# A change to a kernel

A Trainium2 kernel in raw Bass. Each change is traced through the code before it is run; then its result is given, and at the end why.

## The inputs

From the reference program:

~~~python
D_MODEL = 1024
BATCH = 1
SEQ = 1024
DEPTH = 1
N_META = 16
D_MIX = D_MODEL
LRU_WIDTH = D_MIX // 2
LRU_HEADS = 8
LRU_HEAD_DIM = LRU_WIDTH // LRU_HEADS
LRU_CONV = 4
LRU_C = 8.0
MLA_HEADS = 8
QK_NOPE = 64
QK_ROPE = 32
QK_DIM = QK_NOPE + QK_ROPE
V_DIM = (D_MIX - LRU_WIDTH) // MLA_HEADS
Q_LORA = 256
KV_LORA = 128
ROPE_THETA = 10000.0
Q_BLOCK = 128
D_FF = 2816
FFN_CONV = 3
EPS = 1e-6
NEG_INF = -1e30
IN_COLS = 2 * LRU_WIDTH + Q_LORA + KV_LORA + QK_ROPE
kernel_name = "hymba_rglru_mla_convglu_encoder"
_drawn_inputs = setup_inputs
def setup_inputs(seed: int = 0) -> dict:
    key = jax.random.key(seed)
    ks = jax.random.split(key, 32)
    f32 = jnp.float32
    def nrm(k, shape, fan_in):
        return jax.random.normal(k, shape, f32) * (fan_in ** -0.5)
    def gain(k, shape):
        return 1.0 + 0.02 * jax.random.normal(k, shape, f32)
    L = DEPTH
    a0 = jax.random.uniform(ks[10], (L, 2, LRU_WIDTH), f32, 0.9, 0.999)
    return {
        "x": jax.random.normal(ks[0], (BATCH, SEQ, D_MODEL), f32),
        "meta_tokens": jax.random.normal(ks[1], (N_META, D_MODEL), f32),
        "norm_mix_g": gain(ks[2], (L, D_MODEL)),
        "w_in": nrm(ks[3], (L, D_MODEL, IN_COLS), D_MODEL),
        "conv_lru_w": nrm(ks[4], (L, LRU_CONV, LRU_WIDTH), LRU_CONV),
        "conv_lru_b": 0.01 * jax.random.normal(ks[5], (L, LRU_WIDTH), f32),
        "lru_w_a": nrm(ks[6], (L, 2, LRU_HEADS, LRU_HEAD_DIM, LRU_HEAD_DIM), LRU_HEAD_DIM),
        "lru_b_a": 0.1 * jax.random.normal(ks[7], (L, 2, LRU_WIDTH), f32),
        "lru_w_x": nrm(ks[8], (L, 2, LRU_HEADS, LRU_HEAD_DIM, LRU_HEAD_DIM), LRU_HEAD_DIM),
        "lru_b_x": 0.1 * jax.random.normal(ks[9], (L, 2, LRU_WIDTH), f32),
        "lru_lambda": jnp.log(a0) - jnp.log1p(-a0),
        "lru_gate_g": gain(ks[11], (L, LRU_WIDTH)),
        "q_latent_g": gain(ks[12], (L, Q_LORA)),
        "w_uq": nrm(ks[13], (L, Q_LORA, MLA_HEADS * QK_DIM), Q_LORA),
        "kv_latent_g": gain(ks[14], (L, KV_LORA)),
        "w_ukv": nrm(ks[15], (L, KV_LORA, MLA_HEADS * (QK_NOPE + V_DIM)), KV_LORA),
        "q_norm_g": gain(ks[16], (L, QK_DIM)),
        "k_norm_g": gain(ks[17], (L, QK_DIM)),
        "mla_out_g": gain(ks[18], (L, MLA_HEADS * V_DIM)),
        "w_out": nrm(ks[19], (L, D_MIX, D_MODEL), D_MIX),
        "norm_ffn_g": gain(ks[20], (L, D_MODEL)),
        "w_ffn_up": nrm(ks[21], (L, D_MODEL, 2 * D_FF), D_MODEL),
        "conv_ffn_w": nrm(ks[22], (L, FFN_CONV, D_FF), FFN_CONV),
        "conv_ffn_b": 0.01 * jax.random.normal(ks[23], (L, D_FF), f32),
        "w_ffn_down": nrm(ks[24], (L, D_FF, D_MODEL), D_FF),
    }
def setup_inputs(seed=0):
    import zlib
    import numpy as np
    out = dict(_drawn_inputs(seed))
    spreads = {}
    factors = {'lru_b_a': 4.846,
     'lru_b_x': 3.138,
     'lru_gate_g': 5.191,
     'q_latent_g': 5.53,
     'kv_latent_g': 3.043,
     'q_norm_g': 5.045,
     'k_norm_g': 5.48,
     'mla_out_g': 5.512,
     'norm_ffn_g': 5.176,
     'conv_ffn_b': 8.0}
    for name, (base, spread) in spreads.items():
        noise = np.random.default_rng([zlib.crc32(name.encode()), seed]).standard_normal(out[name].shape)
        drawn = base * np.exp(spread * noise) if base else spread * noise
        out[name] = __import__('jax').numpy.asarray(drawn.astype(out[name].dtype))
    for name, factor in factors.items():
        out[name] = (out[name] * factor).astype(out[name].dtype)
    return out
~~~

## The kernel

This version passes the check below. Parts that the changes do not touch are left out, as marked.

~~~python
from contextlib import ExitStack
import numpy as np
import concourse.bass as bass
from concourse import mybir
F32 = mybir.dt.float32
F32R = mybir.dt.float32r
ACT = mybir.ActivationFunctionType
ALU = mybir.AluOpType
AX = mybir.AxisListType
P = 128
D = 1024
KD = D // P
META = 16
SEQ = 1024
T = META + SEQ
XT = SEQ // P
NT = XT + 1
# ... lines 18 to 21 left out
HEADS = 8
NOPE, ROPE = 64, 32
QK = NOPE + ROPE
VD = 64
# ... lines 26 to 44 left out
    def __call__(self, name, at, shape, dtype=F32, parts=P):
# ... lines 46 to 53 left out
def f32(ap):
    return ap.bitcast(F32)
# ... lines 56 to 75 left out
VW = 2 * VD + 2
# ... lines 77 to 80 left out
    at = M_SMALL
# ... lines 82 to 90 left out
def mix_phase(nc, place, con, yl, cq, kpe_fm, lat, psum, dram, sem):
    at = M_A
# ... lines 93 to 103 left out
    rb = place("rb", at, (T,)); at += T
# ... lines 105 to 109 left out
    xt = [place(f"xt{b}", at + T * b, (T,)) for b in range(4)]
# ... lines 111 to 125 left out
    for kind, f in order:
# ... lines 127 to 147 left out
        kind, f = tiles[n]
        eng.wait_ge(sem["unit_done"], at_unit[(kind, f, 2)] + 1)
    with nc.Block() as block:
        @block.sync
        def _(sp):
# ... lines 153 to 175 left out
            sp.dma_start(gw_raw, dram["gate_w"]).then_inc(sem["gw_in"], 16)
            for n, name in enumerate(["ident", "gqk", "rope_c", "rope_s"]):
                sp.dma_start(con[name], dram[name]).then_inc(sem["con_in"], 16)
# ... lines 179 to 181 left out
            sp.dma_start(lat["uq_raw"], dram["w_uq"].rearrange("(k p) n -> p k n", p=P)).then_inc(sem["uq_in"], 16)
            sp.dma_start(lat["ukv_raw"], dram["w_ukv"]).then_inc(sem["ukv_in"], 16)
        @block.gpsimd
        def _(pool):
            link = chain(pool, sem["pool_link"])
            nc.gpsimd.memset(con["ones"], 1.0).then_inc(sem["ones"], 1)
            nc.gpsimd.memset(xpad[:, 0:2], 0.0).then_inc(sem["pads"], 1)
            nc.gpsimd.memset(xpad[:, T + 2:T + 3], 0.0).then_inc(sem["pads"], 1)
            def low_w(n):
# ... lines 191 to 194 left out
                nc.gpsimd.tensor_tensor(w_l[n % 2][:, :, 0:cols], w_raw[n % 2][:, :, 0:cols],
                                        f32(w_h[n % 2][:, :, 0:cols]), ALU.subtract).then_inc(sem["w_split"], 1)
            def low_xc(f):
                pool.wait_ge(sem["xc_hi"], f + 1)
                nc.gpsimd.tensor_tensor(xc_l, xc[f % 2], f32(xc_h), ALU.subtract).then_inc(sem["xc_lo"], 1)
# ... lines 200 to 213 left out
            nc.gpsimd.tensor_tensor(gw_l, gw_raw, f32(gw_h), ALU.subtract).then_inc(sem["gw_split"], 1)
# ... lines 215 to 233 left out
        def _(act):
# ... lines 235 to 243 left out
            for k in range(KD):
                act.wait_ge(sem["xt_in"][k % 4], 16 * (k // 4 + 1))
                nc.scalar.activation(xn_h[:, k, :], xt[k % 4], ACT.Copy, scale=col("mix_g", k)).then_inc(sem["x_hi"], 1)
                if k >= 2:
                    act.wait_ge(sem["x_acc"], k - 1)
                nc.scalar.activation(sq[k % 2], xt[k % 4], ACT.Square).then_inc(sem["x_sq"], 1)
# ... lines 250 to 254 left out
            nc.scalar.activation(con["lam_t"][:, 1, :], con["lam_t"][:, 0, :], ACT.Exp, scale=-1.0).then_inc(sem["lam_e"], 1)
            act.wait_ge(sem["gw_in"], 16)
            nc.scalar.activation(gw_h, gw_raw, ACT.Copy).then_inc(sem["gw_hi"], 1)
            for c, (c0, cn) in enumerate(CH):
                act.wait_ge(sem["unit_read_dve"], dve_reads.index(("s", 0, c)) + 1)
                nc.scalar.activation(rb[:, c0:c0 + cn], rb[:, c0:c0 + cn], ACT.Sqrt).then_inc(sem["std"], 1)
                if c >= 1:
                    high_w(c + 1)
            def high_xc(f):
# ... lines 264 to 267 left out
                nc.scalar.activation(xc_h, xc[f % 2], ACT.Copy).then_inc(sem["xc_hi"], 1)
            high_xc(0)
            high_w(4)
            for f in range(LF):
# ... lines 272 to 275 left out
                for d in range(2):
                    if f:
                        act.wait_ge(sem["scanned"], 2 * (f - 1) + d + 1)
                    for w, out in ((0, A[d]), (1, X[d])):
                        hb = con["hb"][:, 4 * f + 2 * d + w:4 * f + 2 * d + w + 1]
                        for c, (c0, cn) in enumerate(CH):
                            wait_unit(act, ("G", f, d, w, c))
                            nc.scalar.activation(out[:, c0:c0 + cn], bank(("G", f, d, w, c))[:, 0:cn], ACT.Tanh,
                                                 bias=hb, scale=0.5).then_inc(sem["unit_read_act"], 1)
                act.wait_ge(sem["unit_read_act"], 12 * (f + 1))
                p4, n4 = ([con[name][:, 2 * f + d:2 * f + d + 1] for d in range(2)] for name in ("sp4", "sp4n"))
                for d in range(2):
                    nc.scalar.activation(W[d], A[d], ACT.Tanh, bias=p4[d], scale=p4[d]).then_inc(sem["w_tanh"], 1)
                for d in range(2):
                    act.wait_ge(sem["w_tanh"], 2 * f + d + 1)
                    nc.scalar.activation(A[d], A[d], ACT.Exp, bias=n4[d], scale=n4[d]).then_inc(sem["a_ready"], 1)
# ... lines 292 to 301 left out
            for k in range(2):
                act.wait_ge(sem["unit_read_dve"], dve_reads.index(("c", k, 2)) + 1)
                nc.scalar.activation(lat["c_h"][:, k, :], cq[:, k, :], ACT.Copy, scale=col("q_g", k)).then_inc(sem["c_hi"], 1)
            act.wait_ge(sem["unit_done"], at_unit[("G", LF - 1, 1, 1, 2)] + 1)
            act.wait_ge(sem["uq_in"], 16)
            nc.scalar.activation(lat["uq_h"], lat["uq_raw"], ACT.Copy).then_inc(sem["uq_hi"], 1)
            act.wait_ge(sem["ukv_in"], 16)
            nc.scalar.activation(lat["ukv_h"], lat["ukv_raw"], ACT.Copy).then_inc(sem["ukv_hi"], 1)
        @block.vector
        def _(dve):
            link = chain(dve, sem["dve_link"])
            dve.wait_ge(sem["par_in"], 16)
            for k in range(KD):
# ... lines 315 to 318 left out
                if k == 0:
                    dve.wait_ge(sem["w_hi"], 2)
                    nc.vector.tensor_tensor(w_l[1], w_raw[1], f32(w_h[1]), ALU.subtract).then_inc(sem["w1_split"], 1)
# ... lines 322 to 327 left out
            def softplus():
# ... lines 329 to 346 left out
                nc.vector.tensor_scalar(con["sp4n"], s, -LRU_C / 2, None, ALU.mult).then_inc(sem["lam_done"], 1)
# ... lines 348 to 437 left out
            nc.vector.tensor_tensor(lat["uq_l"], lat["uq_raw"], f32(lat["uq_h"]), ALU.subtract).then_inc(sem["uq_lo"], 1)
# ... lines 439 to 443 left out
        def _(pe):
# ... lines 445 to 465 left out
            def squares(c):
                pe.wait_ge(sem["ones"], 1)
# ... lines 468 to 491 left out
    at = M_2
# ... lines 493 to 499 left out
    at = M_CH
# ... lines 501 to 506 left out
def qkv_phase(nc, place, con, cq, kpe_fm, lat, qk, v, bank, sem):
# ... lines 508 to 510 left out
    at = lat["csq_at"]
# ... lines 512 to 514 left out
    at = lat["end"]
# ... lines 516 to 523 left out
    par, ident, ones, stat = con["par"], con["ident"], con["ones"], con["stat"]
# ... lines 525 to 539 left out
    with nc.Block() as block:
        @block.gpsimd
        def _(pool):
            g = con["gqk"][:, :, NOPE:QK].unsqueeze(1).broadcast_to((P, NT, 2, ROPE))
            cs = con["rope_c"].unsqueeze(2).broadcast_to((P, NT, 2, ROPE))
            sn = con["rope_s"].unsqueeze(2).broadcast_to((P, NT, 2, ROPE))
            pool.wait_ge(sem["con_in"], 64)
            nc.gpsimd.tensor_tensor(cg, cs, g, ALU.mult).then_inc(sem["tables"], 1)
# ... lines 548 to 553 left out
            nc.gpsimd.memset(f32(ones_of_v), 1.0).then_inc(sem["v_ones"], 1)
            pool.wait_ge(sem["v_ones"], 1)
            pool.wait_ge(sem["st_mm"], 2)
            for i in range(NT):
                n, _ = token_rows(i)
                pool.wait_ge(sem["v_hi"], i + 1)
                vt = v[0:n, i, :].rearrange("p (h d) -> p h d", h=HEADS)
# ... lines 561 to 564 left out
                if i:
                    pool.wait_ge(sem["rope_done"], i)
# ... lines 567 to 577 left out
        def _(act):
            nc.scalar.activation(csq[:, 2, :], cq[:, 2, :], ACT.Square).then_inc(sem["csq_act"], 1)
            g = par[:, COLS["kv_g"]:COLS["kv_g"] + 1]
            nc.scalar.activation(c_h[:, 2, :], cq[:, 2, :], ACT.Copy, scale=g).then_inc(sem["c_hi"], 1)
            def latent_std(p):
# ... lines 583 to 587 left out
                for n, ts in PARTS[p]:
                    nc.scalar.activation(psq[0:n, ts], st[0:n, ts, 16:16 + ROPE], ACT.Square).then_inc(sem["pe_sq"], 1)
# ... lines 590 to 594 left out
            for i in range(NT):
# ... lines 596 to 598 left out
                if i == 0:
                    act.wait_ge(sem["ukv_lo"], 1)
                for b in range(2):
                    act.wait_ge(sem["q_mm"], 2 * i + b + 1)
                    nc.scalar.activation(q_sb[i % 2][0:n, b * NQ // 2:(b + 1) * NQ // 2], q_ps(i, b)[0:n], ACT.Copy)\
                      .then_inc(sem["q_read"], 1)
# ... lines 605 to 609 left out
                act.wait_ge(sem["q_read"], 2 * i + 2)
# ... lines 611 to 623 left out
                nc.scalar.activation(kvs[i % 2][0:n].rearrange("p h d -> p (h d)"), kv_ps(i)[0:n], ACT.Copy,
                                     scale=r_kv[0:n, i:i + 1]).then_inc(sem["kvs"], 1)
                act.wait_ge(sem["kvs"], i + 1)
                nc.scalar.activation(ksq[0:n], kvs[i % 2][0:n, :, 0:NOPE], ACT.Square).then_inc(sem["squares"], 1)
                vt = v[0:n, i, :].rearrange("p (h d) -> p h d", h=HEADS)
                nc.scalar.activation(vt[:, :, VD:2 * VD], kvs[i % 2][0:n, :, NOPE:], ACT.Copy).then_inc(sem["v_hi"], 1)
            head_std(NT - 1)
        @block.vector
        def _(dve):
# ... lines 633 to 635 left out
            nc.vector.tensor_tensor(ukv_l, ukv_raw, f32(ukv_h), ALU.subtract).then_inc(sem["ukv_lo"], 1)
            dve.wait_ge(sem["c_hi"], 3)
            nc.vector.scalar_tensor_tensor(out=c_l[:, 2, :], in0=cq[:, 2, :], scalar=g, in1=f32(c_h[:, 2, :]),
                                           op0=ALU.mult, op1=ALU.subtract).then_inc(sem["c_lo"], 1)
# ... lines 640 to 647 left out
            def latent_rstd(p):
                done = sum(len(PARTS[j]) for j in range(p + 1))
                dve.wait_ge(sem["kv_std"], done)
                for n, ts in PARTS[p]:
                    nc.vector.reciprocal(r_kv[0:n, ts], r_kv[0:n, ts]).then_inc(sem["kv_rstd"], 1)
                dve.wait_ge(sem["pe_sq"], done)
# ... lines 654 to 676 left out
            def rope_sum(i):
# ... lines 678 to 680 left out
                nc.vector.tensor_tensor(x, ra[0:n], rp[0:n], ALU.add).then_inc(sem["rope_done"], 1)
# ... lines 682 to 706 left out
        def _(pe):
# ... lines 708 to 718 left out
            for i in range(NT):
                n, _ = token_rows(i)
                for b in range(2):
                    if i:
                        pe.wait_ge(sem["q_read"], 2 * (i - 1) + b + 1)
# ... lines 724 to 728 left out
                if i == 0:
                    pe.wait_ge(sem["csq_act"], 1)
# ... lines 731 to 733 left out
                    pe.wait_ge(sem["ukv_lo"], 1)
# ... lines 735 to 739 left out
                    ins = split_products(nc, kv_ps(i)[0:n, cols], c_h[:, 2, tok(i)], c_l[:, 2, tok(i)],
                                         ukv_h[:, cols], ukv_l[:, cols], True, True)
                ins.then_inc(sem["kv_mm"], 1)
# ... lines 743 to 748 stand in the diff
    q_l = [place(f"q_l{b}", at + T * b, (T,), F32R, QK) for b in range(2)]; at += 2 * T
    k_h = [place(f"k_h{b}", at + T * b, (T,), F32R, QK + 1) for b in range(2)]; at += 2 * T
    k_l = [place(f"k_l{b}", at + T * b, (T,), F32R, QK) for b in range(2)]; at += 2 * T
# ... lines 752 to 762 stand in the diff
    r_row = place("r_row", at, (P,), F32R, XT); at += P
    x_one = place("x_one", M_2 + 2 * T, (T,))[QK:QK + 2]
    x_all = place("x_all", M_2 + 4 * T + 2 * T, (T,))[QK:QK + NX]
    x_row = place("x_row", M_2 + 2 * T, (T,), parts=NX)
# ... lines 767 to 774 stand in the diff
    PREPARE = {0: ("tq0", "tq1", "", "tk0"), 1: ("", "tk1", "", "a0"), 2: ("a1", "", "a2", ""), 3: ("a3", "a4", "a5", "tm"),
# ... lines 776 to 787 stand in the diff
                        assert places[i] is None
                        places[i] = (kind, head)
        return places
    steps = [(h, s) for h in range(-1, HEADS + 1) for s in range(SLOTS)]
    jobs = [j for h, s in steps for j in side_jobs(h, s) if j]
# ... lines 793 to 799 stand in the diff
    def before(j):
        n = number[j]
        if n < first:
            return jobs[n - 6:n - 5] if n >= 6 else []
        return jobs[n - 2:n - 1] if n > first else jobs[n - 2:n]
    def hi_upto(j):
        return sum(HIGH.get(i[0], 0) for i in jobs[:number[j]])
    def wait_read(eng, j):
        same = [i for i in jobs[:number[j] + 1] if (i[0] in BY_ACT) == (j[0] in BY_ACT)]
        eng.wait_ge(sem["side_read_act" if j[0] in BY_ACT else "side_read_dve"], len(same))
    gain = {w: con["par"][0:QK, COLS["qk_g"] + i:COLS["qk_g"] + i + 1] for i, w in enumerate("qk")}
    def low(out, x, g, high):
        return nc.vector.scalar_tensor_tensor(out=out, in0=x, scalar=g, in1=f32(high), op0=ALU.mult, op1=ALU.subtract)
    def lows(g):
        return 2 * (g + 1)
    def half_of(h):
        return slice(VD * (h % 2), VD * (h % 2) + VD)
    def y_of(h):
        return ym[half_of(h), h // 2, 0:SEQ]
    def rows(g):
        return P if g % SLOTS < XT else META
    G = HEADS * SLOTS
# ... lines 822 to 842 stand in the diff
            def settle(ins):
                sets[0] += 1
                ins.then_inc(sem["b_set"], 1)
# ... lines 846 to 854 stand in the diff
                kind, h = j
                b = h % 2
                side = side_of(j)
                if kind in HIGH or kind in BY_ACT:
                    act.wait_ge(sem["side_done"], number[j] + 1)
                if kind[:2] in ("tq", "tk"):
                    c = int(kind[2])
                    out = (q_h if kind[1] == "q" else k_h)[b]
                    ins = nc.scalar.activation(out[0:QK, 512 * c:512 * c + 512], side[0:QK], ACT.Copy,
                                               scale=gain[kind[1]])
                elif kind == "tm":
# ... lines 866 to 874 stand in the diff
                elif kind == "xo":
                    ins = nc.scalar.activation(x_v[0:VD, 0, :], side[VD:P, 0:2 * NX], ACT.Copy)
                elif kind == "r":
                    if h:
                        act.wait_ge(sem["row_in"], 16 * h)
                    nc.scalar.activation(r_row, side[0:XT, 0:P], ACT.Copy, scale=-1.0).then_inc(sem["side_read_act"], 1)
                    return
                elif kind[0] == "x":
                    c = int(kind[1])
                    w = 512 if c < 2 else META
                    if h and c == 0:
                        act.wait_ge(sem["x_in"], 16 * h)
                    nc.scalar.activation(x_one[:, 512 * c:512 * c + w], side[0:2, 0:w], ACT.Copy)\
# ... lines 888 to 891 left out
                ins.then_inc(sem["side_hi"], 1)
            for h, s in steps:
                g = SLOTS * h + s
# ... lines 895 to 901 stand in the diff
                    if j:
                        job(j)
                if 0 <= g < G:
                    n = rows(g)
                    act.wait_ge(sem["s_done"], g + 1)
                    if g >= 3:
# ... lines 908 to 914 stand in the diff
                      .then_inc(sem["x_exp"], 1)
                for j in js[2:4]:
                    if j:
                        job(j)
        @block.vector
        def _(dve):
            link = chain(dve, sem["dve_link3"])
            n_hi = [0]
            def job(j):
# ... lines 924 to 926 left out
                if kind in HIGH:
                    n_hi[0] += HIGH[kind]
                    dve.wait_ge(sem["side_hi"], n_hi[0])
                elif kind not in BY_ACT:
                    dve.wait_ge(sem["side_done"], number[j] + 1)
                if kind[:2] in ("tq", "tk"):
                    cs = slice(512 * int(kind[2]), 512 * int(kind[2]) + 512)
                    hi, lo = (q_h[b], q_l[b]) if kind[1] == "q" else (k_h[b], k_l[b])
                    ins = low(lo[:, cs], side[0:QK], gain[kind[1]], hi[0:QK, cs])
                elif kind == "tm":
                    low(q_l[b][:, SEQ:T], side[0:QK, 0:META], gain["q"], q_h[b][0:QK, SEQ:T])
                    ins = low(k_l[b][:, SEQ:T], side[0:QK, META:2 * META], gain["k"], k_h[b][0:QK, SEQ:T])
                elif kind[0] == "a" and kind != "am":
                    i = int(kind[1:])
                    ins = nc.vector.tensor_reduce(mx3[:, i:i + 1], side, AX.X, ALU.max)
                elif kind == "am":
                    s3 = side[:, 0:XT * META].rearrange("p (i n) -> p i n", n=META)
# ... lines 944 to 958 stand in the diff
                                                  f32(xe[:, :, 0:2]), ALU.subtract)
                elif kind == "xo":
                    link(nc.vector.tensor_tensor(x_v[0:VD, 1, :], side[0:VD, 0:2 * NX], x_v[0:VD, 0, :], ALU.add))
                    x4 = x_v[0:VD, 1, :].rearrange("p (h w c) -> p h w c", w=2, c=2)
                    for o in range(2):
                        ins = nc.vector.tensor_tensor(ym[VD * o:VD * o + VD, :, SEQ:SEQ + 2], x4[:, o::2, 0],
# ... lines 965 to 970 left out
            for h, s in steps:
                g = SLOTS * h + s
                js = side_jobs(h, s)
# ... lines 974 to 982 stand in the diff
                    dve.wait_ge(sem["e_hi"], g)
                    if g - 1 >= 2:
                        dve.wait_ge(sem["pv_done"], g - 2)
                    low_half(0)
                for j in js[1:3]:
                    if j:
                        job(j)
                if split:
# ... lines 991 to 996 stand in the diff
                    nc.vector.tensor_scalar(x_v[0:NX, 3, 0:1], x_v[0:NX, 3, 0:1], -SCALE, None, ALU.mult)\
                      .then_inc(sem["x_max"], 1)
                if h == HEADS - 1 and s == 4:
                    dve.wait_ge(sem["x_exp"], 1)
                    link(nc.vector.tensor_reduce(x_v[0:NX, 3, 1:2], x_row, AX.X, ALU.add))
                    link(nc.vector.reciprocal(x_v[0:NX, 3, 2:3], x_v[0:NX, 3, 1:2]))
                    nc.vector.tensor_scalar(x_row, x_row, x_v[0:NX, 3, 2:3], None, ALU.mult).then_inc(sem["x_prob"], 1)
        @block.tensor
        def _(pe):
            def tile_of(i):
                return slice(P * i, P * i + P) if i < XT else slice(SEQ, T)
            def job(j):
# ... lines 1009 to 1022 left out
                elif kind == "am":
                    pe.wait_ge(sem["side_hi"], hi_upto(j))
                    for t in range(XT):
                        ins = nc.tensor.matmul(side[:, META * t:META * t + META], q_h[b][0:QK, tile_of(t)],
                                               k_h[b][0:QK, SEQ:T], start=True, stop=True)
                elif kind[0] == "a":
                    pe.wait_ge(sem["side_hi"], hi_upto(j))
                    c, t = divmod(int(kind[1:]), XT)
                    ins = nc.tensor.matmul(side, q_h[b][0:QK, tile_of(t)], k_h[b][0:QK, 512 * c:512 * c + 512],
                                           start=True, stop=True)
# ... lines 1033 to 1051 stand in the diff
                    ks, qs = slice(512 * c, 512 * c + w), slice(T - 2, T)
                    if c == 0:
                        wait_read(pe, ("tm", h))
                    nc.tensor.matmul(side[0:2, 0:w], q_h[b][0:QK, qs], k_h[b][0:QK, ks], start=True, stop=False)
                    nc.tensor.matmul(side[0:2, 0:w], q_l[b][:, qs], k_h[b][0:QK, ks], start=False, stop=False)
                    ins = nc.tensor.matmul(side[0:2, 0:w], q_h[b][0:QK, qs], k_l[b][:, ks], start=False, stop=True)
                elif kind == "xt":
# ... lines 1059 to 1065 left out
                ins.then_inc(sem["side_done"], 1)
            def meta_pv(m):
                side = side_of(("xo", HEADS - 1))
                if m == 0:
                    wait_read(pe, ("xt", HEADS - 1))
# ... lines 1071 to 1080 left out
            def scores(g, c):
# ... lines 1082 to 1084 left out
                cs = slice(512 * c, 512 * c + 512)
                if c == 0:
                    if s == 0:
                        pe.wait_ge(sem["row_in"], 16 * (h + 1))
                    if g >= 2:
                        pe.wait_ge(sem["e_hi"], g - 1)
                out = s_ps(g)[0:rows(g), cs]
                nc.tensor.matmul(out, k_h[b][:, ks], q_h[b][:, cs], start=True, stop=False)
                nc.tensor.matmul(out, k_h[b][0:QK, ks], q_l[b][:, cs], start=False, stop=False)
                ins = nc.tensor.matmul(out, k_l[b][:, ks], q_h[b][0:QK, cs], start=False, stop=True)
                if c == 1:
                    ins.then_inc(sem["s_done"], 1)
            def pv(g, c):
                h, s = divmod(g, SLOTS)
                n = rows(g)
                if c == 0:
                    pe.wait_ge(sem["e_hi"], g + 1)
# ... lines 1102 to 1118 stand in the diff
                    if 0 <= g < G:
                        scores(g, c)
                    place_job(h, s, js, c)
# ... lines 1122 to 1125 left out
Q2 = SEQ + 2
# ... lines 1127 to 1132 left out
def out_phase(nc, place, con, yl, ym, h, raw0, hn_h, hn_l, up, bank, dram, sem):
    half = D // 2
    at = M_3
# ... lines 1136 to 1150 left out
    par, ident, ones = con["par"], con["ident"], con["ones"]
    stat = con["stat"].rearrange("p a b -> p (a b)")
    r_y, ss2, r2 = stat[:, 0:2 * NT], stat[:, 32:32 + NT], stat[:, 48:48 + NT]
    side = bank(6, 2)
# ... lines 1155 to 1167 left out
    with nc.Block() as block:
        @block.sync
        def _(sp):
            sp.dma_start(hm, dram["meta_tm"][META - 2:META, :]).then_inc(sem["res_in"], 16)
            sp.dma_start(fg, dram["ffn_g"]).then_inc(sem["res_in"], 16)
            for k in range(KD):
                if k >= 4:
                    sp.wait_ge(sem["wo_lo"], KD + k - 3)
                sp.dma_start(raw1[k % 4], dram["w_out"][P * k:P * k + P, half:]).then_inc(sem["wo_in"][k % 4], 16)
            sp.wait_ge(sem["wo_lo"], 2 * KD)
            sp.dma_start(up["raw"], dram["w_up"][0].rearrange("p a k n -> p (a k) n")).then_inc(sem["up_in"], 16)
        @block.gpsimd
        def _(pool):
            for u, (c, i) in enumerate(units):
                n = rows(i)
                pool.wait_ge(sem["y_hi"], 2 * u + 1)
                nc.gpsimd.tensor_tensor(y_l[u % 2][:, 0:LF, 0:n], yl[:, :, yl_cols(i)], f32(y_h[u % 2][:, 0:LF, 0:n]),
                                        ALU.subtract).then_inc(sem["y_lo"], 1)
                pool.wait_ge(sem["y_hi"], 2 * u + 2)
                nc.gpsimd.tensor_tensor(y_l[u % 2][:, LF:, 0:n], ym[:, :, ym_cols(i)], f32(y_h[u % 2][:, LF:, 0:n]),
                                        ALU.subtract).then_inc(sem["y_lo"], 1)
            pool.wait_ge(sem["wo_mm"], 2 * NT)
            pool.wait_ge(sem["up_hi"], 1)
            nc.gpsimd.tensor_tensor(up["l"], up["raw"], f32(up["h"]), ALU.subtract).then_inc(sem["up_lo"], 1)
        @block.scalar
        def _(act):
            def split_y(u):
# ... lines 1195 to 1198 left out
                nc.scalar.activation(y_h[u % 2][:, 0:LF, 0:n], yl[:, :, yl_cols(i)], ACT.Copy).then_inc(sem["y_hi"], 1)
                nc.scalar.activation(y_h[u % 2][:, LF:, 0:n], ym[:, :, ym_cols(i)], ACT.Copy).then_inc(sem["y_hi"], 1)
            def split_w(m):
# ... lines 1202 to 1207 left out
                nc.scalar.activation(wo_h[m // KD][:, k, :], raw_of(m), ACT.Copy, scale=g).then_inc(sem["wo_hi"], 1)
# ... lines 1209 to 1213 left out
            for k in range(KD):
# ... lines 1215 to 1219 left out
                if w == 0:
                    nc.scalar.activation(ysq[k % 2][:, 0:2], yl[:, k, META - 2:META], ACT.Square).then_inc(sem["ysq"], 1)
                    nc.scalar.activation(ysq[k % 2][:, 2:], yl[:, k, META:], ACT.Square).then_inc(sem["ysq"], 1)
                else:
                    nc.scalar.activation(ysq[k % 2][:, 0:2], ym[:, k - LF, SEQ:], ACT.Square).then_inc(sem["ysq"], 1)
                    nc.scalar.activation(ysq[k % 2][:, 2:], ym[:, k - LF, 0:SEQ], ACT.Square).then_inc(sem["ysq"], 1)
# ... lines 1226 to 1261 left out
            nc.scalar.activation(up["h"], up["raw"], ACT.Copy).then_inc(sem["up_hi"], 1)
# ... lines 1263 to 1265 left out
        def _(dve):
# ... lines 1267 to 1294 left out
            def add_groups(u):
                c, i = units[u]
                n = rows(i)
                cs = slice(half * c, half * c + half)
# ... lines 1299 to 1317 left out
            def low_h(t):
# ... lines 1319 to 1321 left out
                nc.vector.tensor_tensor(hn_l[:, :, cols(i)], side.rearrange("p (k n) -> p k n", k=KD)[:, :, 0:n],
                                        f32(hn_h[:, :, cols(i)]), ALU.subtract).then_inc(sem["hn_lo"], 1)
# ... lines 1324 to 1372 left out
def ffn_phase(nc, place, con, h, hn_h, hn_l, up_0, bank, dram, out, sem):
    at = M_3
# ... lines 1375 to 1390 left out
    at = M_YL
# ... lines 1392 to 1408 left out
    with nc.Block() as block:
# ... lines 1410 to 1432 left out
        def _(pool):
            def low_up(t, e):
                pool.wait_ge(sem["up_hi"], t + 1)
                nc.gpsimd.tensor_tensor(up_l[e], up_raw, f32(up_h[e]), ALU.subtract).then_inc(sem["up_lo"], 1)
            def low_dn(t, e):
                pool.wait_ge(sem["dn_hi"], t + 1)
                nc.gpsimd.tensor_tensor(dn_l[e], dn_raw[e], f32(dn_h[e]), ALU.subtract).then_inc(sem["dn_lo"], 1)
# ... lines 1440 to 1447 left out
        def _(act):
            def high_up(t, e):
                act.wait_ge(sem["up_in"], 16 * t + 16)
                nc.scalar.activation(up_h[e], up_raw, ACT.Copy).then_inc(sem["up_hi"], 1)
            high_up(1, 1)
            def group(g, down=True, more=True):
                for e in range(2):
# ... lines 1455 to 1465 left out
                    nc.scalar.activation(dn_h[e], dn_raw[e], ACT.Copy).then_inc(sem["dn_hi"], 1)
                    act.wait_ge(sem["prod"], t + 1)
                    nc.scalar.activation(a_h[e], pr, ACT.Copy).then_inc(sem["a_hi"], 1)
# ... lines 1469 to 1473 left out
        def _(dve):
# ... lines 1475 to 1478 left out
            def group(g, down=True):
                for e in range(2):
# ... lines 1481 to 1500 left out
                    nc.vector.tensor_tensor(a_l[e], pr, f32(a_h[e]), ALU.subtract).then_inc(sem["a_lo"], 1)
# ... lines 1502 to 1512 left out
        def _(pe):
            def up(g, e, first):
# ... lines 1515 to 1518 left out
                for k in range(KD):
                    for c in range(3):
                        cs = slice(third * c, third * c + third)
# ... lines 1522 to 1526 left out
                for k in range(KD):
                    for c in range(2):
                        cs = slice(2 + 512 * c, 2 + 512 * c + 512)
# ... lines 1530 to 1532 left out
            def down(g):
# ... lines 1534 to 1536 left out
                for u in range(NU):
                    i, c = divmod(u, 2)
                    ts, cs = slice(P * i, P * i + P), slice(512 * c, 512 * c + 512)
# ... lines 1540 to 1551 left out
                up(g, 1, False)
            over_groups(pe, first, group, group)
            down(GROUPS - 1)
SEMS = """par_in gw_in con_in x_hi x_sq x_lo x_acc ones pads w_split gw_split xc_hi xc_lo a_ready a_sq scanned gelu
# ... lines 1556 to 1562 stand in the diff
a_lo dn_mm dn_read stored""".split()
def build(nc, dram, out):
    with ExitStack() as ctx:
        place = Place(nc)
        con = constants(place)
        sem = {n: ctx.enter_context(nc.semaphore(n)) for n in SEMS}
# ... lines 1569 to 1580 left out
        mix_phase(nc, place, con, yl, cq, (kpe, xpad), lat, [bank(b) for b in range(8)], dram, sem)
        qk = place("qk", M_QK, (NT, 2 * HEADS * QK))
        v = place("v", M_V, (NT, HEADS * VW), F32R)
        qkv_phase(nc, place, con, cq, kpe, lat, qk, v, bank, sem)
# ... lines 1585 to 1587 left out
        attention_phase(nc, place, con, qk, v, ym, h, wo_raw, bank, dram, sem)
# ... lines 1589 to 1591 left out
        out_phase(nc, place, con, yl, ym, h, wo_raw, hn_h, hn_l, up_0, bank, dram, sem)
        ffn_phase(nc, place, con, h, hn_h, hn_l, up_0, bank, dram, out, sem)
def _pack(inputs):
# ... lines 1595 to 1620 left out
    rc, rs = np.zeros((P, NT, ROPE), np.float32), np.zeros((P, NT, ROPE), np.float32)
    for i in range(NT):
        n, t0 = token_rows(i)
        rc[:n, i] = np.concatenate([cos[t0:t0 + n], cos[t0:t0 + n]], 1)
        rs[:n, i] = np.concatenate([-sin[t0:t0 + n], sin[t0:t0 + n]], 1)
    gqk = np.broadcast_to(np.stack([a["q_norm_g"][0], a["k_norm_g"][0]])[None], (P, 2, QK))
    up = a["w_ffn_up"][0].reshape(KD, P, 2, NFF, P).transpose(3, 1, 2, 0, 4)
    return {
        "x_tm": a["x"][0], "meta_tm": a["meta_tokens"],
        "x_fm": np.ascontiguousarray(h0.T.reshape(KD, P, T)),
        "par": par, "gate_w": gw.reshape(P, 4 * LF, P), "w_in": a["w_in"][0],
        "ident": np.eye(P, dtype=np.float32), "gqk": np.ascontiguousarray(gqk), "rope_c": rc, "rope_s": rs,
# ... lines 1633 to 1646 stand in the diff
    nc = _bacc.Bacc("TRN2", target_bir_lowering=False, num_devices=1)
    arrays, dram = {}, {}
# ... lines 1649 to 1654 stand in the diff
    return r.results[0]["out_0"].reshape(1, SEQ, D)
~~~

## The check

Each version is built for the chip and then run in the instruction-level simulator with its race detector on. The run must end, and the outputs must be finite and agree with the reference within bounds. A version can fail by a data race, a semaphore race, a deadlock, NaN or inf, wrong values, a read of memory that it has not written, or a refusal by the build. The simulator fills memory that was never written with NaN and refuses most reads of bytes that still belong to an earlier tile. The race detector takes semaphore waits and drains, with what follows from them, as order. Queue order serves between TensorE's matmuls and transposes, except in the row-tile case below; on another engine it does not order a compute instruction's write after an earlier compute instruction's read, whatever the distance. It also counts as data races, when nothing orders them, two engines on one PSUM bank and 32-partition quadrant, reads included; two matmuls from different row tiles of one tiling mode into one bank and quadrant; and two Pool instructions in which different Q7 cores both read or both write the same 16 partitions, the cores being counted from each operand's start partition. A wait on an engine's compute instruction covers its earlier compute instructions. Most reads of SBUF or PSUM bytes last written under another tensor's name are refused, padding included.

## Change 1, to the kernel above

~~~diff
--- before.py
+++ after.py
@@ -743,6 +743,7 @@
 M_YM = WORDS - (KD // 2) * (SEQ + 2) - 8
 M_YM -= M_YM % 8
 SLOTS = NT
+STACK = 80
 def attention_phase(nc, place, con, qk, v, ym, h_res, wo_raw, bank, dram, sem):
     at = M_2
     q_h = [place(f"q_h{b}", at + T * b, (T,), F32R, QK + 1) for b in range(2)]; at += 2 * T
@@ -752,11 +753,12 @@
     e_h = [place(f"e_h{b}", at + SEQ * b, (SEQ,), F32R) for b in range(3)]; at += 3 * SEQ
     e_l = [place(f"e_l{b}", at + SEQ * b, (SEQ,), F32R) for b in range(2)]; at += 2 * SEQ
     e_f = [place(f"e_f{b}", at + SEQ * b, (SEQ,)) for b in range(3)]; at += 3 * SEQ
-    sel = place("sel", at, (XT, VD))
-    at += XT * VD
+    e_m = place("e_meta", at, (SEQ,), F32R, STACK); at += SEQ
+    v_m = place("v_meta", con["late"], (HEADS, VD + 2), F32R, STACK)
     o_sb = place("o_sb", at, (SEQ,)); at += SEQ
-    sel_r = place("sel_r", con["late"], (XT, VD), F32R, 40)
-    rl_r = place("rl_r", at, (P,), F32R, 40); at += P
+    rb = place("sum_recip", at, (SEQ,), parts=VD)
+    at += SEQ
+    rs = place("sum_cols", at, (XT,)); at += XT
     NX = 2 * HEADS
     x_e = place("x_e", at, (NT, HEADS, 4), F32R); at += 2 * NT * NX
     x_v = place("x_v", at, (4, 2 * NX)); at += 8 * NX
@@ -767,8 +769,8 @@
     assert at <= M_YM, (at, M_YM)
     SCALE = float(np.float32(1.0) / np.sqrt(np.float32(QK)))
     mx = con["lam_t"].rearrange("p a b -> p (a b)")
-    mx3, mx_all, rl = mx[:, 0:3 * XT], mx[:, 24:24 + XT], mx[:, 32:32 + XT]
-    ident, ones = con["ident"], con["ones"]
+    mx3, mx_all = mx[:, 0:3 * XT], mx[:, 24:24 + XT]
+    ident = con["ident"]
     def s_ps(g):
         return bank(2 * (g % 2), 2)
     o_ps = bank(4, 2)
@@ -776,12 +778,11 @@
                4: ("", "a6", "", "a7"), 5: ("a8", "a9", "a10", ""), 6: ("a11", "a12", "a13", ""),
                7: ("a14", "a15", "am", "r"), 8: ("", "", "", "")}
     CURRENT = {0: ("", "", "x0", ""), 1: ("x1", "", "x2", "")}
-    FINISH = {2: ("", "l", "", "rt"), 4: ("b0", "", "b1", "")}
     META_QUERIES = {5: ("xt", "", "", ""), 7: ("", "", "", "xo")}
     NONE = ("", "", "", "")
     def side_jobs(h, s):
         places = [None] * 4
-        for plan, head in [(PREPARE, h + 1), (CURRENT, h), (FINISH, h - 1), (META_QUERIES, h)]:
+        for plan, head in [(PREPARE, h + 1), (CURRENT, h), (META_QUERIES, h)]:
             if 0 <= head < HEADS and not (plan is META_QUERIES and h != HEADS - 1) and not (plan is CURRENT and h < 0):
                 for i, kind in enumerate(plan.get(s, NONE)):
                     if kind:
@@ -793,7 +794,7 @@
     number = {j: n for n, j in enumerate(jobs)}
     first = len([j for s in range(SLOTS) for j in side_jobs(-1, s) if j])
     BY_ACT = {"r", "x0", "x1", "x2"}
-    HIGH = {"tq0": 1, "tq1": 1, "tk0": 1, "tk1": 1, "tm": 2, "rt": 1, "xt": 1, "xo": 1}
+    HIGH = {"tq0": 1, "tq1": 1, "tk0": 1, "tk1": 1, "tm": 2, "xt": 1, "xo": 1}
     def side_of(j):
         n = number[j]
         return bank([6, 7, 0, 1, 2, 3][n % 6] if n < first else 6 + (n - first) % 2, 1)
@@ -822,21 +823,33 @@
     with nc.Block() as block:
         @block.sync
         def _(sp):
-            sp.dma_start(sel, dram["sel"]).then_inc(sem["sel_in"], 16)
+            def recip_row(h):
+                sp.wait_ge(sem["o_read"], h + 1)
+                sp.dma_start(rs, o_sb[VD:VD + 1].rearrange("p (a b) -> p a b", b=XT)).then_inc(sem["sums_in"], 16)
+                sp.wait_ge(sem["sums_recip"], h + 1)
+                sp.dma_start(dram["recip"].rearrange("(a b) -> a b", b=XT), rs).then_inc(sem["recip_row"], 16)
+                sp.wait_ge(sem["recip_row"], 16 * (h + 1))
+                if h:
+                    sp.wait_ge(sem["y_mul"], h)
+                sp.dma_start(rb, dram["recip"].unsqueeze(0).broadcast_to([VD, SEQ])).then_inc(sem["recip_in"], 16)
             for h in range(HEADS):
                 wait_read(sp, ("r", h))
                 sp.dma_start(f32(q_h[h % 2][QK:QK + 1, 0:SEQ].rearrange("p (t n) -> p t n", n=P)), f32(r_row))\
                   .then_inc(sem["row_in"], 16)
                 wait_read(sp, ("x2", h))
                 sp.dma_start(x_all[2 * h:2 * h + 2], x_one).then_inc(sem["x_in"], 16)
+                if 0 < h < HEADS - 1:
+                    recip_row(h - 1)
             sp.wait_ge(sem["x_in"], 16 * HEADS)
             sp.wait_ge(sem["pv_done"], G - 3 * SLOTS)
             sp.dma_start(x_row, x_all).then_inc(sem["x_row_in"], 16)
+            recip_row(HEADS - 2)
             sp.wait_ge(sem["side_done"], number[("tm", HEADS - 1)] + 1)
             for k in range(KD):
                 sp.dma_start(wo_raw[k], dram["w_out"][P * k:P * k + P, 0:D // 2]).then_inc(sem["wo_first"], 16)
             for i in range(XT):
                 sp.dma_start(h_res[:, i, :], dram["x_tm"][P * i:P * i + P, :]).then_inc(sem["res_in"], 16)
+            recip_row(HEADS - 1)
         @block.gpsimd
         def _(pool):
             sets = [0]
@@ -846,9 +859,12 @@
                 pool.wait_ge(sem["b_set"], sets[0])
             for b in range(2):
                 settle(nc.gpsimd.memset(f32(k_h[b][QK:QK + 1, 0:T]), 1.0))
-            settle(nc.gpsimd.memset(f32(rl_r), 0.0))
-            pool.wait_ge(sem["sel_in"], 16)
-            settle(nc.gpsimd.tensor_copy(sel_r, sel[0:40]))
+            settle(nc.gpsimd.memset(f32(e_m), 0.0))
+            settle(nc.gpsimd.memset(f32(v_m), 0.0))
+            vt = v[0:META, XT, :].rearrange("p (h d) -> p h d", h=HEADS)
+            settle(nc.gpsimd.tensor_copy(v_m[0:META], vt[:, :, VD:VW]))
+            settle(nc.gpsimd.tensor_copy(v_m[32:32 + META], vt[:, :, VD:VW]))
+            settle(nc.gpsimd.tensor_copy(v_m[64:64 + META, :, 0:VD], vt[:, :, 0:VD]))
         @block.scalar
         def _(act):
             def job(j):
@@ -866,9 +882,6 @@
                     nc.scalar.activation(q_h[b][0:QK, SEQ:T], side[0:QK, 0:META], ACT.Copy, scale=gain["q"])\
                       .then_inc(sem["side_hi"], 1)
                     ins = nc.scalar.activation(k_h[b][0:QK, SEQ:T], side[0:QK, META:2 * META], ACT.Copy, scale=gain["k"])
-                elif kind == "rt":
-                    act.wait_ge(sem["b_set"], 4)
-                    ins = nc.scalar.activation(rl_r[0:XT], side[0:XT, 0:P], ACT.Copy)
                 elif kind == "xt":
                     ins = nc.scalar.activation(x_e.rearrange("p t h c -> p (t h) c")[:, :, 0:2],
                                                side[:, 0:NT * NX].rearrange("p (n c) -> p n c", c=2), ACT.Copy)
@@ -895,7 +908,7 @@
                 if h >= 1 and s == 2:
                     act.wait_ge(sem["pv_done"], SLOTS * h)
                     if h >= 2:
-                        wait_read(act, ("b1", h - 2))
+                        act.wait_ge(sem["y_mul"], h - 1)
                     nc.scalar.activation(o_sb[0:VD + 2], o_ps[0:VD + 2], ACT.Copy).then_inc(sem["o_read"], 1)
                 js = side_jobs(h, s)
                 for j in js[0:2]:
@@ -908,7 +921,14 @@
                         act.wait_ge(sem["e_lo"], lows(g - 3))
                         act.wait_ge(sem["pv_done"], g - 2)
                     nc.scalar.activation(e_f[g % 3][0:n], s_ps(g)[0:n], ACT.Exp, scale=SCALE)
-                    nc.scalar.activation(e_h[g % 3][0:n], s_ps(g)[0:n], ACT.Exp, scale=SCALE).then_inc(sem["e_hi"], 1)
+                    if s == XT:
+                        if h == 0:
+                            act.wait_ge(sem["b_set"], 7)
+                        nc.scalar.activation(e_m[0:n], s_ps(g)[0:n], ACT.Exp, scale=SCALE)
+                        ins = nc.scalar.activation(e_m[64:64 + n], s_ps(g)[0:n], ACT.Exp, scale=SCALE)
+                    else:
+                        ins = nc.scalar.activation(e_h[g % 3], s_ps(g), ACT.Exp, scale=SCALE)
+                    ins.then_inc(sem["e_hi"], 1)
                 if h == HEADS - 1 and s == 4:
                     act.wait_ge(sem["x_max"], 1)
                     nc.scalar.activation(x_row, x_row, ACT.Exp, bias=x_v[0:NX, 3, 0:1], scale=SCALE)\
@@ -944,15 +964,6 @@
                     link(nc.vector.tensor_reduce(mx3[:, 2 * XT:3 * XT], s3, AX.X, ALU.max))
                     wait_read(dve, ("a15", h))
                     ins = nc.vector.tensor_reduce(mx_all, mx3.rearrange("p (c t) -> p t c", c=3), AX.X, ALU.max)
-                elif kind == "l":
-                    ins = nc.vector.reciprocal(rl, side[:, 0:2 * XT].rearrange("p (i t) -> p i t", t=2)[:, :, 0])
-                elif kind == "rt":
-                    ins = nc.vector.tensor_tensor(rl_r[32:32 + XT], side[0:XT, 0:P], f32(rl_r[0:XT]), ALU.subtract)
-                elif kind in ("b0", "b1"):
-                    c = int(kind[1])
-                    y = y_of(h)[:, 512 * c:512 * c + 512]
-                    dve.wait_ge(sem["o_read"], h + 1)
-                    ins = nc.vector.tensor_tensor(y, side[0:VD], o_sb[0:VD, 512 * c:512 * c + 512], ALU.mult)
                 elif kind == "xt":
                     xe = x_e.rearrange("p t h c -> p (t h) c")
                     ins = nc.vector.tensor_tensor(xe[:, :, 2:4], side[:, 0:NT * NX].rearrange("p (n c) -> p n c", c=2),
@@ -974,9 +985,14 @@
                 split = 0 <= g - 1 < G
                 n = rows(g - 1)
                 def low_half(c):
+                    if n == META:
+                        if c == 0:
+                            nc.vector.tensor_tensor(e_m[32:32 + n], e_f[(g - 1) % 3][0:n], f32(e_m[0:n]), ALU.subtract)\
+                              .then_inc(sem["e_lo"], 2)
+                        return
                     cs = slice(512 * c, 512 * c + 512)
-                    nc.vector.tensor_tensor(e_l[(g - 1) % 2][0:n, cs], e_f[(g - 1) % 3][0:n, cs],
-                                            f32(e_h[(g - 1) % 3][0:n, cs]), ALU.subtract).then_inc(sem["e_lo"], 1)
+                    nc.vector.tensor_tensor(e_l[(g - 1) % 2][:, cs], e_f[(g - 1) % 3][:, cs],
+                                            f32(e_h[(g - 1) % 3][:, cs]), ALU.subtract).then_inc(sem["e_lo"], 1)
                 if js[0]:
                     job(js[0])
                 if split:
@@ -991,6 +1007,12 @@
                     low_half(1)
                 if js[3]:
                     job(js[3])
+                if h >= 1 and s == (4 if h < HEADS else 2):
+                    dve.wait_ge(sem["sums_in"], 16 * h)
+                    nc.vector.reciprocal(rs, rs).then_inc(sem["sums_recip"], 1)
+                if h >= 1 and s == (7 if h < HEADS else 2):
+                    dve.wait_ge(sem["recip_in"], 16 * h)
+                    nc.vector.tensor_tensor(y_of(h - 1), rb, o_sb[0:VD], ALU.mult).then_inc(sem["y_mul"], 1)
                 if h == HEADS - 1 and s == 3:
                     dve.wait_ge(sem["x_row_in"], 16)
                     link(nc.vector.tensor_reduce(x_v[0:NX, 3, 0:1], x_row, AX.X, ALU.max))
@@ -1033,19 +1055,6 @@
                 elif kind == "r":
                     wait_read(pe, ("am", h))
                     ins = nc.tensor.transpose(side[0:XT, 0:P], mx_all, ident)
-                elif kind == "l":
-                    pe.wait_ge(sem["o_read"], h + 1)
-                    for t in range(XT):
-                        ins = nc.tensor.matmul(side[:, 2 * t:2 * t + 2], o_sb[VD:VD + 1, tile_of(t)], ones[VD:VD + 1, 0:2],
-                                               start=True, stop=True)
-                elif kind == "rt":
-                    wait_read(pe, ("l", h))
-                    ins = nc.tensor.transpose(side[0:XT, 0:P], rl, ident)
-                elif kind in ("b0", "b1"):
-                    wait_read(pe, ("rt", h))
-                    for t in range(4):
-                        ins = nc.tensor.matmul(side[0:VD, tile_of(t)], sel_r[:, 4 * int(kind[1]) + t, :], rl_r,
-                                               start=True, stop=True)
                 elif kind in ("x0", "x1", "x2"):
                     c = int(kind[1])
                     w = 512 if c < 2 else META
@@ -1102,17 +1111,21 @@
                     if s == 0 and h:
                         pe.wait_ge(sem["o_read"], h)
                 at = VW * h
-                low, high = v[0:n, s, at:at + VD], v[0:n, s, at + VD:at + VW]
                 cs = slice(512 * c, 512 * c + 512)
-                nc.tensor.matmul(o_ps[0:VD + 2, cs], high, e_h[g % 3][0:n, cs], start=s == 0, stop=False)
-                nc.tensor.matmul(o_ps[0:VD, cs], low, e_h[g % 3][0:n, cs], start=False, stop=False)
-                pe.wait_ge(sem["e_lo"], lows(g) - 1 + c)
-                ins = nc.tensor.matmul(o_ps[0:VD + 2, cs], high, e_l[g % 2][0:n, cs], start=False, stop=s == XT)
+                if s == XT:
+                    pe.wait_ge(sem["e_lo"], lows(g))
+                    ins = nc.tensor.matmul(o_ps[0:VD + 2, cs], v_m[:, h, :], e_m[:, cs], start=False, stop=True)
+                else:
+                    low, high = v[:, s, at:at + VD], v[:, s, at + VD:at + VW]
+                    nc.tensor.matmul(o_ps[0:VD + 2, cs], high, e_h[g % 3][:, cs], start=s == 0, stop=False)
+                    nc.tensor.matmul(o_ps[0:VD, cs], low, e_h[g % 3][:, cs], start=False, stop=False)
+                    pe.wait_ge(sem["e_lo"], lows(g) - 1 + c)
+                    ins = nc.tensor.matmul(o_ps[0:VD + 2, cs], high, e_l[g % 2][:, cs], start=False, stop=False)
                 if c == 1:
                     ins.then_inc(sem["pv_done"], 1)
             for h, s in steps:
                 if (h, s) == (0, 0):
-                    pe.wait_ge(sem["b_set"], 4)
+                    pe.wait_ge(sem["b_set"], 2)
                 js = side_jobs(h, s)
                 g = SLOTS * h + s
                 for c in range(2):
@@ -1556,7 +1569,7 @@
 y_lru lam_e lam_done w_hi gw_hi w1_split w_tanh std conv unit_done unit_read_act unit_read_dve var_lru
 sqrt_lru pool_link act_link dve_link uq_in ukv_in csq uq_hi ukv_hi uq_lo v_hi v_lo roped c_hi c_lo kv_var
 kv_std kv_rstd q_mm kv_mm st_mm squares summed kvs k_scaled q_scaled head_var head_std dve_link2 tables
-csq_act pe_sq ukv_lo q_read rope_done v_ones sel_in b_set e_hi e_lo side_done side_hi
+csq_act pe_sq ukv_lo q_read rope_done v_ones b_set sums_in sums_recip recip_row recip_in y_mul e_hi e_lo side_done side_hi
 side_read_act side_read_dve s_done pv_done o_read x_y x_exp dve_link3 x_max x_row_in x_in row_in
 x_prob wo_first wo_lo wo_hi res_in y_hi y_lo ysq ysum y_var y_std yss_mm wo_mm h_done h_sq h_var h_std hn
 hn_t hn_hi hn_lo dve_link4 up_in up_hi up_lo dn_hi dn_lo gate_mm up_mm gate_read conv_a conv2 silu prod a_hi
@@ -1633,14 +1646,7 @@
         "w_uq": a["w_uq"][0], "w_ukv": a["w_ukv"][0], "w_out": a["w_out"][0],
         "ffn_g": np.ascontiguousarray(np.broadcast_to(a["norm_ffn_g"][0][None], (P, D))),
         "w_up": np.ascontiguousarray(up), "w_down": a["w_ffn_down"][0],
-        "sel": _selectors(),
     }
-def _selectors():
-    s = np.zeros((P, XT, VD), np.float32)
-    for i in range(XT):
-        s[i, i] = 1.0
-        s[32 + i, i] = 1.0
-    return s
 def kernel(**inputs):
     import concourse.bacc as _bacc
     from concourse.bass_utils import run_bass_kernel_spmd as _run
@@ -1649,6 +1655,7 @@
     for name, a in _pack(inputs).items():
         arrays[f"in_{name}"] = a
         dram[name] = nc.dram_tensor(f"in_{name}", a.shape, mybir.dt.from_np(a.dtype), kind="ExternalInput").ap()
+    dram["recip"] = nc.dram_tensor("recip", (SEQ,), F32, kind="Internal").ap()
     out = nc.dram_tensor("out_0", (SEQ, D), F32, kind="ExternalOutput").ap()
     build(nc, dram, out)
     r = _run(nc, [arrays], core_ids=[0])
~~~

### Trace

**1. Inventory, in the diff's order.**
- `STACK = 80` is added.
- `sel`, `sel_r`, `rl_r` go. `e_m` (80 partitions, 1024 words), `v_m` (80 partitions, 8×66, at `con["late"]`), `rb` (64 partitions, 1024), `rs` (128×8) come.
- `rl` and the local `ones` go.
- `FINISH` jobs `l`, `rt`, `b0`, `b1` go, so job numbers and the bank 6/7 rotation shift.
- SP gains `recip_row`: `o_sb` row 64 to `rs`, to DRAM `recip`, to `rb`.
- Pool does two more memsets and three copies, on `b_set`.
- ACT writes meta exponentials to `e_m`. DVE writes the meta low part there with `e_lo` += 2, and takes the reciprocal and final product.
- PE uses one 80-row matmul for the meta tile, and its `b_set` wait falls from 4 to 2.
- Semaphores, inputs and the internal DRAM tensor follow.

**2. Space and names.** Growth at `at` is 1024+1024+8−512−128 = 1416 words, guarded by `assert at <= M_YM`. `M_2` is not printed, so no total can be formed. `v_m` takes 528 words where `sel_r` took 512. The extent of `con["late"]` is not printed, so this rests unproved. Remaining uses of the local `ones` in omitted lines cannot be checked; every printed use is removed.

**3. Does the stacked product give the right sum?** Per head, `v` holds 64 low words, 64 high words and 2 ones.
- `v_m[0:16]` and `v_m[32:48]` take `VD:VW`, 66 words. `v_m[64:80, :, 0:VD]` takes the low words.
- `e_m` holds high at 0:16, low at 32:48, high at 64:80.
- The sum is high·e_h + high·e_l + low·e_h, as in the three removed matmuls. Rows 16–31 and 48–63 are zero on both sides. `v_m[64:80, :, 64:66]` is zero, so the ones count once per e part.

Both tensors are memset over all 80 partitions first, under their own names, so no NaN enters the contraction.

**4. Pool set-up.** Sets: two for `k_h`, two memsets, three copies, seven in all. Each `settle` waits `b_set` for its own number, so copies reading partitions 0–15 and writing 32 or 64 never overlap another Pool instruction. `b_set` 2 covers the `k_h` ones row that `scores` reads. ACT waits `b_set` 7 at g=8 before touching `e_m`. PE first reads `v_m` after `e_lo` ≥ 18, which follows DVE's `e_hi` ≥ 9 and hence ACT's wait. Later heads follow in sequence.

**5. `e_m` is a single buffer. Is it overwritten early?** Trip g=17 (h=1): ACT waits `e_lo` ≥ lows(14)=30 and `pv_done` ≥ 15, so `pv(14)` and therefore `pv(8)` are finished, and DVE's read of `e_m[0:16]` for g=8 is counted below 30. DVE writes `e_m[32:48]` at step 18 after `e_hi` ≥ 18, itself after ACT's wait. Last trip g=71 waits `pv_done` ≥ 69, covering `pv(62)`. The two ACT writes are covered by the one increment on the later instruction.

**6. Operands.** DVE's subtraction takes `e_f[0:16]` and `e_m[0:16]`, both SBUF from quadrant 0, output at 32. The Trainium skill on VectorE asks for equal start quadrants of two SBUF inputs, and they are equal. The final product reads `rb` and `o_sb` from partition 0 and writes half 0 or 64. The matmul has 80 contraction rows on both operands, 66 output partitions and 512 columns, inside one bank.

**7. The `e_lo` count.** Tile g must bring the total to 2(g+1). At g=8: after tile 7 it is 16; `low_half(0)` adds 2, giving 18=lows(8); `low_half(1)` returns. Tile 9, c=0 waits lows(9)−1=19, right. The meta pv waits 18 already at c=0; before, it waited 17 there, which `low_half(0)` also supplied, so no earlier release is needed. An overview line in the Trainium skill says compute semaphores increment by 1; whether an immediate of 2 is refused is not stated. This stays a small doubt.

**8. The reciprocal chain.** `rs[a,b]` is sum 8a+b, and the store writes `recip` at the same index, so the broadcast row is in token order. Head 0: ACT's `o_read` 1 at (1,2); SP loads `rs`; DVE at (1,4) waits `sums_in` 16; SP stores after `sums_recip` 1 and waits `recip_row` 16; `rb` loads; DVE at (1,7) waits `recip_in` 16.
- DRAM and `rs` reuse: the skill's DMA page says only full completion orders dependent DMAs. Store of head 1 follows `sums_recip` 2, which DVE issues after `recip_in` 16. `rs` reload follows SP's `recip_row` wait.
- `rb` reuse waits `y_mul` ≥ h. `o_sb` reuse at (2,2) waits `y_mul` ≥ 1, which also follows the row-64 read.

Each semaphore has one DMA in flight at a time, so increments cannot mix.

**9. Can SP and DVE block each other?** Middle, h=3: SP passes r(3) from (2,7), x2(3) from (3,1), then needs `o_read` 3 from (3,2) and `sums_recip` 3 from (3,4). DVE's next wait on SP is at (3,7). SP's next `row_in` needs r(4) from (3,7) and is reached in time for (4,0). At h=7 the loop skips `recip_row`; SP issues `x_row` first, which DVE needs at (7,3), then `recip_row(6)`, needed at (7,4) and (7,7). At h=8, s=2, ACT raises `o_read` to 8, SP runs `recip_row(7)` after non-blocking load issues, and DVE executes reciprocal, then product. No cycle appears.

**10. Removed jobs: which waits went too?** Order at h=7 is now x0, x1, x2, xt, xo. The bank of xo was last used by b1, read by DVE; now by x2, read by ACT. `meta_pv` waits only `wait_read(pe, ("xt", HEADS - 1))`, a DVE count. Does that cover ACT's read of x2? DVE's xt job at (7,5) follows its wait `x_row_in` ≥ 16 at (7,3); that DMA follows `x_in` 128, which follows SP's `wait_read(sp, ("x2", h))` for head 7. The order holds transitively. Elsewhere `before(j)` recomputes the predecessor two jobs back, and `HIGH` loses `rt` together with its increment. `o_ps` keeps `pe.wait_ge(sem["o_read"], h)`.

**11. Weighing.** No ordering or arithmetic fault was found. The riskiest new access is the single `e_m`, closed by `act.wait_ge(sem["pv_done"], g - 2)`; next is xo's bank, closed through `x_row_in`. Residual doubts are the unprinted space (a refusal, or overlap past `con["late"]`) and the increment of 2. The forecast is that the version passes.

Verdict before the run: it passes the check (chance of passing: 80 in 100).

### Result

The version passed the check.

## Why change 1 passed

A near version deadlocked:

~~~text
DeadlockException: Deadlock detected!
simulate(): machine quiescent with 44 timeline(s) still parked — deadlock:
  core 0 I-2729: parked on SemWait { wait: SyncWait { sync_type: semaphore, id: 168, ant_name: Some("sums_recip"), wait_mode: sem_ge_imm, wait_value: Some(7), wait_reg: None }, receive_overhead_ns: 0 }
  core 0 I-3307: parked on SemWait { wait: SyncWait { sync_type: semaphore, id: 184, ant_name: Some("x_max"), wait_mode: sem_ge_imm, wait_value: Some(1), wait_reg: None }, receive_overhead_ns: 8 }
[cut]
~~~

From that version to this one:

~~~diff
--- before.py
+++ after.py
@@ -839,9 +839,10 @@
                 wait_read(sp, ("x2", h))
                 sp.dma_start(x_all[2 * h:2 * h + 2], x_one).then_inc(sem["x_in"], 16)
-                if h:
+                if 0 < h < HEADS - 1:
                     recip_row(h - 1)
             sp.wait_ge(sem["x_in"], 16 * HEADS)
             sp.wait_ge(sem["pv_done"], G - 3 * SLOTS)
             sp.dma_start(x_row, x_all).then_inc(sem["x_row_in"], 16)
+            recip_row(HEADS - 2)
             sp.wait_ge(sem["side_done"], number[("tm", HEADS - 1)] + 1)
             for k in range(KD):
~~~

The place most easily broken is the order in which the sync queue reaches `sp.dma_start(x_row, x_all)` in the last head. The vector queue is in order. At (7,3) it runs `dve.wait_ge(sem["x_row_in"], 16)`, and only at (7,4) does it issue the reciprocal that raises `sums_recip` to 7.

`recip_row(6)` waits for exactly that 7. This version's `if 0 < h < HEADS - 1:` keeps it out of the loop's last trip, and `recip_row(HEADS - 2)` stands after the `x_row` load. So `x_row_in` no longer depends on `sums_recip` 7.

The near version wrote `if h:`, which called `recip_row(6)` inside trip h = 7, ahead of that load. Sync then waited for `sums_recip` 7 while vector waited for `x_row_in` 16: a cycle. The message shows one park on `sums_recip` with `wait_value: Some(7)`, likely sync. The park on `x_max` 1 is likely the scalar queue at (7,4), since vector would raise `x_max` after the same (7,3) wait. Vector's own park is not among the two printed. The deciding rule comes from the code, the order of waits on two queues; the message confirms it.

Earlier trips have no `x_row_in` wait, so `recip_row(h - 1)` is harmless there.

On a chip. No chip run of this version is shown, and a pass in the simulator leaves that open.

The trace in hindsight. The forecast was right. Step 9 decided it: "SP issues x_row first, which DVE needs at (7,3), then recip_row(6), needed at (7,4) and (7,7)" is the order whose reversal hung.

The recounts hold: 1416 words, 528 against 512, seven `b_set` increments, `lows(8)` = 18 and `lows(14)` = 30.

The pass settles, for build and simulator, the space left open in step 2 and the `e_lo` increment of 2 in step 7. Step 10's claim that `meta_pv` "waits only" on xt rests partly on left-out lines; its chain through `x_row_in` does follow from printed ones.

To carry over. When a helper with blocking waits is added to an in-order queue that also feeds another engine, check at the last loop trip that what the helper waits for does not come after that engine's wait on a later instruction of the same queue.
